# A change to a kernel

A Trainium2 kernel in raw Bass. Each change is traced through the code before it is run; then its result is given, and at the end why.

## The inputs

From the reference program:

~~~python
D_MODEL = 1024
BATCH = 1
SEQ = 1024
DEPTH = 2
GRID_W = 64
CTX_LEN = 256
N_MIXERS = 3
Q_BLOCK = 128
ROPE_THETA = 10000.0
NORM_EPS = 1e-6
GQA_HEAD_DIM = 128
GQA_HEADS = D_MODEL // GQA_HEAD_DIM
GQA_KV_HEADS = GQA_HEADS // 4
GQA_GROUP = GQA_HEADS // GQA_KV_HEADS
GQA_WIDTH = GQA_HEADS * GQA_HEAD_DIM
GQA_KV_WIDTH = GQA_KV_HEADS * GQA_HEAD_DIM
GQA_PROJ = 2 * GQA_WIDTH + 2 * GQA_KV_WIDTH
NA_HEAD_DIM = 64
NA_HEADS = D_MODEL // NA_HEAD_DIM
NA_WIDTH = NA_HEADS * NA_HEAD_DIM
NA_KH = 8
NA_KW = 16
NA_PROJ = 4 * NA_WIDTH
MLA_HEADS = 8
MLA_Q_LORA = 512
MLA_KV_LORA = 256
MLA_NOPE = 128
MLA_ROPE = 64
MLA_V = 128
MLA_WIDTH = MLA_HEADS * MLA_V
MLA_PROJ = MLA_Q_LORA + MLA_KV_LORA + MLA_ROPE + MLA_WIDTH
kernel_name = 'hybrid_gqa_natten_mla_prefix_dit'
_drawn_inputs = setup_inputs
def setup_inputs(seed: int = 0) -> dict:
    key = jax.random.key(seed)
    ks = jax.random.split(key, 24)
    f32 = jnp.float32
    D = D_MODEL
    n_a = len(range(0, DEPTH, N_MIXERS))
    n_b = len(range(1, DEPTH, N_MIXERS))
    n_c = len(range(2, DEPTH, N_MIXERS))
    def dense(k, shape):
        return jax.random.normal(k, shape, f32) * shape[-2] ** -0.5
    def gain(k, shape):
        return 1.0 + 0.05 * jax.random.normal(k, shape, f32)
    return {
        'x': jax.random.normal(ks[0], (BATCH, SEQ, D), f32),
        'c': jax.random.normal(ks[1], (BATCH, D), f32),
        'ctx': jax.random.normal(ks[2], (BATCH, CTX_LEN, D), f32),
        'c_ctx': jax.random.normal(ks[3], (D,), f32),
        'mod_w': 0.5 * dense(ks[4], (DEPTH, D, 3 * D)),
        'mod_b': 0.01 * jax.random.normal(ks[5], (DEPTH, 3 * D), f32),
        'norm_g': gain(ks[6], (DEPTH, D)),
        'final_g': gain(ks[7], (D,)),
        'ga_w_in': dense(ks[8], (n_a, D, GQA_PROJ)),
        'ga_q_g': gain(ks[9], (n_a, GQA_HEAD_DIM)),
        'ga_k_g': gain(ks[10], (n_a, GQA_HEAD_DIM)),
        'ga_w_out': dense(ks[11], (n_a, GQA_WIDTH, D)),
        'na_w_in': dense(ks[12], (n_b, D, NA_PROJ)),
        'na_rpb': 0.1 * jax.random.normal(ks[13], (n_b, NA_HEADS, 2 * NA_KH - 1, 2 * NA_KW - 1), f32),
        'na_w_out': dense(ks[14], (n_b, NA_WIDTH, D)),
        'mla_w_in': dense(ks[15], (n_c, D, MLA_PROJ)),
        'mla_q_g': gain(ks[16], (n_c, MLA_Q_LORA)),
        'mla_kv_g': gain(ks[17], (n_c, MLA_KV_LORA)),
        'mla_w_uq': dense(ks[18], (n_c, MLA_Q_LORA, MLA_HEADS * (MLA_NOPE + MLA_ROPE))),
        'mla_w_ukv': dense(ks[19], (n_c, MLA_KV_LORA, MLA_HEADS * (MLA_NOPE + MLA_V))),
        'mla_w_out': dense(ks[20], (n_c, MLA_WIDTH, D)),
    }
def setup_inputs(seed=0):
    import zlib
    import numpy as np
    out = dict(_drawn_inputs(seed))
    spreads = {}
    factors = {'ctx': 3.382, 'mod_b': 8.0, 'norm_g': 8.0, 'ga_q_g': 8.0, 'ga_k_g': 8.0, 'na_rpb': 8.0}
    for name, (base, spread) in spreads.items():
        noise = np.random.default_rng([zlib.crc32(name.encode()), seed]).standard_normal(out[name].shape)
        drawn = base * np.exp(spread * noise) if base else spread * noise
        out[name] = __import__('jax').numpy.asarray(drawn.astype(out[name].dtype))
    for name, factor in factors.items():
        out[name] = (out[name] * factor).astype(out[name].dtype)
    return out
~~~

## The kernel

This version passes the check below. Parts that the changes do not touch are left out, as marked.

~~~python
from contextlib import ExitStack, contextmanager
import numpy as np
import concourse.bass as bass
from concourse import mybir
ALU = mybir.AluOpType
ACT = mybir.ActivationFunctionType
F32 = mybir.dt.float32
F32R = mybir.dt.float32r
AX = mybir.AxisListType.X
P = 128
D = 1024
KT = D // P
NCTX, NLAT = 256, 1024
T = NCTX + NLAT
TT = T // P
CT = NCTX // P
GRID_W = 64
# ... lines 18 to 20 left out
QH, KVH = 8, 2
GROUP = QH // KVH
NH, ND = 16, 64
KH, KW = 8, 16
# ... lines 25 to 27 left out
STRIPS, HALVES = 4, 2
STRIP_W, KEY_W = GRID_W // STRIPS, 2 * KW
STRIP_KEYS = ROWS * KEY_W
# ... lines 31 to 36 left out
PAIRS = NH // 2
# ... lines 38 to 70 left out
    def sb(self, name, shape, dt=F32):
        size = int(np.prod(shape[1:])) * 4
        size = (size + 63) // 64 * 64
        for r in self.free:
            if r[0] + size <= r[1]:
                at = r[0]
                r[0] += size
                return self.nc.alloc_sbuf_tensor_at(name, shape, dt, offset=at)
        raise ValueError(f"{name}: {size} bytes in {self.free}")
# ... lines 80 to 97 left out
    def scope(self, *ranges):
        keep = self.stack, self.free
        self.free = [[self.BASE + int(a * 1024), self.BASE + int(b * 1024)] for a, b in ranges]
        with ExitStack() as inner:
            self.stack = inner
            yield
        self.stack, self.free = keep
# ... lines 105 to 161 left out
        self.loaded = [c.sem(f"fw_loaded{half}_{tag}") for half in range(2)]
# ... lines 163 to 176 left out
        self.io, self.consts, self.mod, self.cols, self.banks = io, consts, mod, cols, banks
        self.row, self.w, self.halves = rows, bufs, halves
        self.loaded = [c.sem(f"wside_loaded{tag}_{i}") for i in range(len(bufs))]
        self.mm, self.rows, self.turned, self.colsd, self.gains = (c.sem(f"{x}{tag}") for x in (
            "side_mm", "side_rows", "side_turned", "side_cols", "side_gains"))
    def load(self, sp, g):
        half, n = g % 2, len(self.w)
# ... lines 184 to 186 left out
        at = j * D + b * 512
# ... lines 188 to 190 left out
        u, half, n = g // 2, g % 2, len(self.w)
# ... lines 192 to 214 left out
        at = KT * j + 4 * b
# ... lines 216 to 226 left out
def norm_and_first_projections(c, io, consts, xt, hi, lo, mod, cols, first, wbuf, qk, kd, khi, klo, vhi, vlo, inv, q_split, w):
# ... lines 228 to 230 left out
    NQK, N = QH + KVH, QH + KVH + KT
    G0, V0 = (QH + KVH + KVH) * HD, (QH + KVH) * HD
    RING = 6
    with c.scope(AREA_SCRATCH):
        work, stage = c.sb("qk_work", [P, 2, T]), c.sb("g_stage", [P, 2, T])
# ... lines 236 to 271 left out
        loaded, w_hi, w_lo, mm = (c.sem(x) for x in ("w_loaded", "w_hi", "w_lo", "mm_done"))
# ... lines 273 to 287 left out
        with c.block() as block:
# ... lines 289 to 528 left out
            def _(dve):
                def low(n):
                    half = slice((n % 2) * P, (n % 2 + 1) * P)
# ... lines 532 to 641 left out
def bias_space(sp, io, kind, spaced):
    shift = (0, -8, -16)[kind]
    for c in range(STRIP_W):
        k0 = (max(c - 8, 0), c, min(8 + c, 16))[kind]
        at = k0 + shift - c + GRID_W - 1
# ... lines 647 to 680 left out
def grouped_attention(c, io, consts, qk, khi, klo, vhi, vlo, inv_qk, q_split, wa, w_out):
# ... lines 682 to 686 left out
    with c.scope(AREA_H, (170, 171)):
# ... lines 688 to 698 left out
        S, TB, O = c.ps("S", [P, S_RING, 512]), c.ps("TB", [P, 2, 512]), c.ps("O", [P, 512])
# ... lines 700 to 703 left out
        td, hid, lod = c.sem("g_turned"), c.sem("g_pt_hi"), c.sem("g_pt_lo")
        pvd, od, gl = c.sem("g_pv"), c.sem("g_out"), c.sem("g_gate_in")
        filled, spaced, tabled = c.sem("bias_filled"), c.sem("bias_spaced"), c.sem("bias_tabled")
        def pt(p):
            q = p % GQA_N
            half = slice((q % 2) * P, (q % 2) * P + P)
# ... lines 710 to 729 left out
        with c.block() as block:
# ... lines 731 to 809 left out
            def _(dve):
# ... lines 811 to 828 left out
                def low(h, p, k):
# ... lines 830 to 865 left out
            def _(act):
# ... lines 867 to 870 left out
                def exps(h, p, k):
# ... lines 872 to 875 left out
                    act.activation(prob[:, p % 5, a:a + n], S[:, score_bank(p, k), 0:n], ACT.Exp,
                                   bias=nm[:, p % 5:p % 5 + 1],
                                   scale=q_scale(h - 1, p) if p < 0 else q_scale(h, p),
# ... lines 879 to 909 left out
            def _(pool):
# ... lines 911 to 915 left out
                def gate(h, gr):
# ... lines 917 to 919 left out
                    at_least(pool, gl, 1, 16 * head, 15)
# ... lines 921 to 945 left out
DIRECT = 2
NP2 = len(PAIRS2)
def pair_ops(j):
    if j < DIRECT:
        return ["A11", "A12", "A21", "A22"]
    return ["A11", "S1", "S2", "A12", "S3", "S4", "A22"] + (["A21"] if PAIRS2[j][0] == "k" else [])
OP0 = [sum(len(pair_ops(i)) for i in range(j)) for j in range(NP2 + 1)]
NOPS = OP0[NP2]
OP_OF = [(j, r, name) for j in range(NP2) for r, name in enumerate(pair_ops(j))]
SLOTS = 5
def pair_blocks(j):
    return [(0, 0), (0, 1), (1, 0), (1, 1)] if j < DIRECT else [(0, 0), (1, 1), (0, 1), (1, 0)]
def split_block(j, i, f):
    return 4 * sum(kind != "g" for kind, _ in PAIRS2[:j]) + pair_blocks(j).index((i, f))
# ... lines 960 to 962 left out
    before = sum(4 if kind == "k" else 2 for kind, _ in PAIRS2[:j])
# ... lines 964 to 971 left out
def out_and_second_projections(c, io, consts, mod, qk, hi, lo, wa, w1, keys, bias0, w_out, w, w_out1):
    nc = c.nc
    ORDER = [*range(CT, TT), *range(CT)]
    N = TT
    wa_hi, wa_lo = wa
    w1_hi, w1_lo = w1
    with c.scope((171.5, 203.5)):
        w1_raw = c.sb("w_last_raw", [P, KT, D])
    with c.scope((128, 138)):
        vstage, gate1 = c.sb("v2_stage", [P, 3, 512], F32R), c.sb("gate1_row", [P, D])
    with c.scope((152, 168)):
        o_hi = c.sb("o_hi", [P, 2, KT, P], F32R)
        gate, scaled = c.sb("gate_row", [P, D]), c.sb("h_rows", [P, KT, P])
    with c.scope((203, 203.5)):
        ss, root, inv = c.sb("x1_sums", [P, N]), c.sb("x1_root", [P, N]), c.sb("x1_inv", [P, N])
    with c.scope((120, 152)):
        wb_hi, wb_lo = c.sb("w_out_hi_b", [P, 4, D], F32R), c.sb("w_out_lo_b", [P, 4, D], F32R)
    with c.scope((136, 152)):
        wb_raw = c.sb("w_out_raw_b", [P, 4, D])
    with c.scope(AREA_H):
        hi_x = c.sb("x_in_h", [P, KT, T])
    with c.scope(AREA_H):
        h_unused, lo_raw = c.sb("h_hi_raw", [P, KT, T]), c.sb("h_lo_raw", [P, KT, T])
    with c.scope((80, 120)):
        o_lo = c.sb("o_lo", [P, KT, T], F32R)
    with c.scope((80, 120)):
# ... lines 998 to 1003 stand in the diff
        t4_raw = c.sb("t4_raw", [P, 4, 512])
    with c.scope((120, 136)):
        t1_hi, t1_lo = c.sb("t1_hi", [P, 4, 512], F32R), c.sb("t1_lo", [P, 4, 512], F32R)
    with c.scope((128, 136)):
        t1_raw = c.sb("t1_raw", [P, 4, 512])
    with c.scope((162, 178)):
        raws = [c.sb(f"w2_raw{i}", [P, KT, 256]) for i in (1, 0)][::-1]
    with c.scope((178, 203)):
        whi, wlo = c.sb("w2_hi", [P, SLOTS, 4, P], F32R), c.sb("w2_lo", [P, SLOTS, 4, P], F32R)
        part16b, cstage = c.sb("part_p16b", [P, 512]), c.sb("k_ctx_stage", [P, 2, NCTX], F32R)
    with c.scope((188, 198)):
        wsum = c.sb("w2_sum", [P, SLOTS, 4, P])
    with c.scope((80, 128)):
# ... lines 1017 to 1023 stand in the diff
        gstage = c.sb("g2_stage", [P, 3, 2 * NLAT])
    part16 = [part16a, part16b]
    with c.scope():
# ... lines 1027 to 1035 left out
        mm, td, x1d, sqd, rtd, rcd, xnd = (c.sem(x) for x in (
            "o_mm", "gated", "x1_done", "x1_squared", "x1_rooted", "x1_recip", "x1_normed"))
        trd, scd, hid, lod = (c.sem(x) for x in ("h_turned", "h_scaled", "h2_hi", "h2_lo"))
        loaded, w2h, w2l, mm2 = [c.sem(f"w2_loaded{i}") for i in range(2)], c.sem("w2_hi_done"), c.sem("w2_lo_done"), c.sem("mm2")
# ... lines 1040 to 1042 left out
        t1h, t2h, t3h, t4h = (c.sem(f"t{i}_hi_done") for i in (1, 2, 3, 4))
        t1l, t2l, t3l, t4l = (c.sem(f"t{i}_lo_done") for i in (1, 2, 3, 4))
        kept, p16d, p165d, p167d = (c.sem(x) for x in ("p1_kept", "p16_done", "p165_done", "p167_done"))
        c11, c22, c12, c21 = (c.sem(x) for x in ("c11_done", "c22_done", "c12_done", "c21_done"))
        outh, outl, outg = c.sem("p2_hi_out"), c.sem("p2_lo_out"), c.sem("p2_gate_out")
        cmm, cth, ctl, cst = (c.sem(x) for x in ("k_ctx_mm", "k_ctx_hi", "k_ctx_lo", "k_ctx_stored"))
        stored = [c.sem(f"p2_stored{i}") for i in range(3)]
        vld = [c.sem(f"vw2_loaded{i}") for i in range(2)]
        vh, vl, vmm, voh, vout = (c.sem(x) for x in ("vw2_hi", "vw2_lo", "vmm2", "v2_hi", "v2_lo"))
# ... lines 1052 to 1062 left out
        def acc(n, b):
            return ps[:, 2 * (n % 2) + b, :]
        def halves(ap, b):
            return ap[:, 4 * b:4 * b + 4, :]
# ... lines 1067 to 1075 stand in the diff
        MOVING = {"A11": (part_of_h(hi, 0, 0), part_of_h(lo, 0, 0)), "A12": (part_of_h(hi, 1, 0), part_of_h(lo, 1, 0)),
                  "S4": (part_of_h(hi, 1, 1), part_of_h(lo, 1, 1)), "A22": (t4_hi, t4_lo), "S1": (t1_hi, t1_lo),
                  "S2": (t2_hi, t2_lo), "S3": (t3_hi, t3_lo)}
        BANK_RING = (0, 1, 3, 4, 5, 2)
        def bank(j, r):
            return ps[:, BANK_RING[(7 * (j - DIRECT) + r) % len(BANK_RING)], :]
        def direct_bank(j, i, f):
            return [[[6, 7], [0, 1]], [[3, 4], [5, 2]]][j][i][f]
        def block_source(j, i, f):
            if j < DIRECT:
                return ps[:, direct_bank(j, i, f), :]
            return {(0, 0): part1, (1, 1): part22, (0, 1): part165, (1, 0): part16[j % 2]}[i, f][:, :]
# ... lines 1088 to 1094 stand in the diff
            else:
                eng.wait_ge(outl, split_block(j, i, f) + 1)
        def v_stored_by(u):
            return sum(16 if o % TT < CT else 32 for o in range(u % 3, u, 3))
        def strips(ap):
            return ap.rearrange("p (r s c) -> p s r c", s=STRIPS, c=STRIP_W)
        def placed(ap, f):
            return ap.rearrange("p (s f r c) -> p f s r c", s=STRIPS, f=HALVES, c=STRIP_W)[:, f, :, :, :]
        def strip_keys(ap, s):
            return ap.rearrange("p (r w) -> p r w", w=GRID_W)[:, :, FIRST_COL[s]:FIRST_COL[s] + KEY_W]
        with c.block() as block:
            @block.sync
            def _(sp):
# ... lines 1108 to 1118 left out
                def first_weights():
                    sp.wait_ge(freed, 1)
                    for n in range(2):
                        half = slice(n * P, (n + 1) * P)
                        sp.dma_start(raws[0][:, :, half], w[:, half].rearrange("(k p) n -> p k n", p=P)).then_inc(first[n], 16)
                def spill():
                    sp.wait_ge(lod, N - CT)
                    for x, from_ in enumerate((hi, lo)):
                        sp.dma_start(io["b12"][x], part_of_h(from_, 0, 1).bitcast(F32)).then_inc(spilled, 16)
                def restore():
                    sp.wait_ge(mm2, OP0[NP2 - 1] + 5)
                    for x, to in enumerate((hi, lo)):
# ... lines 1131 to 1150 stand in the diff
                                 .rearrange("(k p) n -> p k n", p=P)).then_inc(vld[i % 2], 16)
                def store(j, i, f=None):
                    kind, m = PAIRS2[j][0], PAIRS2[j][1] + i
                    item = item_of(j, i, f or 0)
# ... lines 1155 to 1161 stand in the diff
                    else:
                        sp.wait_ge(outl, split_block(j, i, f) + 1)
# ... lines 1164 to 1170 stand in the diff
                            if kind == "q":
                                sp.dma_start(io["kq"][m, :, other, at + 512:at + 768].rearrange("s p n -> p s n"),
                                             from_).then_inc(stored[slot], 16)
                def store_ctx(j, i):
                    sp.wait_ge(ctl, 2 * keys_before(j) + i + 1)
                    for low in range(2):
                        for a in range(2):
                            sp.dma_start(io["kc"][PAIRS2[j][1] + i, 64 * low:64 * low + 64, a, :],
                                         cstage[64 * a:64 * a + 64, low, :].bitcast(F32)).then_inc(cst, 16)
                def v_store(u):
                    i, t = u // TT, u % TT
                    sp.wait_ge(vout, u + 1)
                    from_ = vstage[:, u % 3, :].bitcast(F32).rearrange("p (a n) -> p a n", a=2)
                    if t < CT:
                        sp.dma_start(io["vc"][2 * i:2 * i + 2, :, t, :].rearrange("a p n -> p a n"), from_).then_inc(vst[u % 3], 16)
                        return
                    for x in range(2):
                        row = 2 * (t - CT) + x
                        sp.dma_start(io["vd"][2 * i:2 * i + 2, row % 4, :, row // 4, :].rearrange("a c n -> c a n"),
                                     from_[GRID_W * x:GRID_W * x + GRID_W]).then_inc(vst[u % 3], 16)
                def last_weights(k):
                    if k == 0:
                        sp.wait_ge(mm2, NOPS)
# ... lines 1194 to 1199 stand in the diff
                    if j < DIRECT:
                        store(j, 1)
                    elif kind == "k":
                        store(j, 1, 1)
# ... lines 1204 to 1211 left out
                for n in range(N):
                    if n >= 1 and n + 4 < N:
                        sp.wait_ge(trd, n)
                        x_in(n + 4)
                    if n < NLAT // P:
# ... lines 1217 to 1220 left out
                for j in range(NP2):
                    if j:
                        rest_of(j - 1)
                    if j + 2 < NP2:
                        weights(j + 2)
                    if j < DIRECT:
                        store(j, 0)
                    if j == NP2 - 1:
# ... lines 1229 to 1233 left out
                rest_of(NP2 - 1)
                v_weights(1)
                v_weights(2)
                def first_inputs():
                    sp.wait_ge(vmm, 3 * TT)
                    sp.wait_ge(vl, 4)
# ... lines 1240 to 1256 left out
            def _(pe):
# ... lines 1258 to 1272 left out
                def step(n):
# ... lines 1274 to 1277 left out
                    for part in range(2):
                        for b in range(2):
# ... lines 1280 to 1288 left out
                            if part == 0 and b == 1 and n == N - 1:
# ... lines 1290 to 1295 left out
                    last.then_inc(mm, 1)
# ... lines 1297 to 1304 left out
                def direct(j, r):
                    o, i, half = OP0[j] + r, r // 2, r % 2
# ... lines 1307 to 1332 left out
                def product(j, r, name):
# ... lines 1334 to 1341 left out
                    if PAIRS2[j][0] == "k" and name[0] == "A":
                        i, half = int(name[1]) - 1, int(name[2]) - 1
                        begins = name in ("A11", "A22")
                        if begins:
                            if j == NP2 - KT // 2 and i == 0:
                                pe.wait_ge(lod, N)
# ... lines 1348 to 1354 left out
                    last.then_inc(mm2, 1)
# ... lines 1356 to 1360 left out
                def gate1_row():
                    pe.wait_ge(c21, NP2 - DIRECT)
# ... lines 1363 to 1366 left out
                for i in range(VB):
                    _, vwhi, vwlo = v_buffers(i)
                    pe.wait_ge(vl, i + 1)
                    for t in range(TT):
# ... lines 1371 to 1373 left out
                        elif V_RING[u] in (6, 7):
                            pe.wait_ge(ctl, 2 * keys_before(NP2) - 1 + u)
                        elif V_RING[u] == 0:
                            pe.wait_ge(c12, NP2 - DIRECT)
# ... lines 1378 to 1389 left out
            def _(act):
                def o_high(n):
                    if n >= 2:
                        act.wait_ge(mm, n - 1)
                    act.copy(o_hi[:, n % 2, :, :], qk[:, :, tokens(n)]).then_inc(ohd, 1)
                def w_high(k):
                    act.wait_ge(wl[k], 16)
                    act.copy(wb_hi[:, k, :], wb_raw[:, k, :]).then_inc(whd, 1)
                def gate_row(s):
                    act.wait_ge(gt, s + 1)
                    if s:
                        act.wait_ge(td, N - CT)
                    act.copy(gate[:, :], ps[:, 6:8, :].rearrange("p a n -> p (a n)")).then_inc(gd, 1)
                def norm(n):
# ... lines 1404 to 1406 left out
                    act.activation(root[:, n:n + 1], ss[:, n:n + 1], ACT.Sqrt, bias=consts["eps"][:, :],
                                   scale=1.0 / D).then_inc(rtd, 1)
                    act.wait_ge(rcd, n + 1)
                    act.activation(work(n), x_tile(n), ACT.Copy, scale=inv[:, n:n + 1]).then_inc(xnd, 1)
                def scale(n):
                    s = 1 if ORDER[n] < CT else 0
                    act.wait_ge(trd, n + 1)
                    if n:
                        act.wait_ge(lod, n)
                    for k in range(KT):
                        last = act.activation(scaled[:, k, :], ps[:, 4 + k // 4, (k % 4) * P:(k % 4 + 1) * P], ACT.Identity,
                                              scale=mod[:, 1, 8 + k, s:s + 1], bias=mod[:, 1, k, s:s + 1])
# ... lines 1419 to 1424 left out
                for n in range(N):
                    if n == N - CT - 1:
                        gate_row(1)
                    norm(n)
                    if n + 2 < N:
                        o_high(n + 2)
                    scale(n)
                def cast(o):
                    if o >= NOPS:
                        return
                    j, r, name = OP_OF[o]
                    if o >= SLOTS:
                        act.wait_ge(mm2, o - SLOTS + 1)
                    if name[0] == "A":
                        act.wait_ge(loaded[j % 2], 16 * ((j + 1) // 2))
                        from_ = operand(j, name)
                    else:
                        act.wait_ge(summed, combos_before(o) + 1)
                        from_ = wsum[:, o % SLOTS, :, :]
                    act.copy(whi[:, o % SLOTS, :, :], from_).then_inc(w2h, 1)
                def keep(j):
                    act.wait_ge(mm2, OP0[j] + 1)
                    if j > DIRECT:
                        consumed(act, j - 1, 0, 0)
                    act.copy(part1[:, :], bank(j, 0)).then_inc(kept, 1)
                def high(j, i, f):
                    kind = PAIRS2[j][0]
                    from_, slot = block_source(j, i, f), item_of(j, i, f) % 3
                    act.wait_ge(stored[slot], stored_by(item_of(j, i, f)))
                    if j < DIRECT:
# ... lines 1455 to 1469 stand in the diff
                    n = 2 * keys_before(j) + i
                    act.wait_ge(mm2, OP0[j] + (4 if i == 0 else 8))
                    if n:
                        act.wait_ge(cst, 64 * n)
# ... lines 1474 to 1479 stand in the diff
                act.wait_ge(t1s, 3)
                act.copy(t1_hi[:, :, :], t1_raw[:, :, :]).then_inc(t1h, 1)
                for j, r, name in OP_OF:
                    o, t, kind = OP0[j] + r, j - DIRECT, PAIRS2[j][0]
# ... lines 1484 to 1494 left out
                    if t >= 1:
                        if r == 0:
                            high(j - 1, 0, 1)
                            if PAIRS2[j - 1][0] == "k":
                                high_ctx(j - 1, 1)
                        if r == 1:
# ... lines 1501 to 1520 stand in the diff
                for u in range(VB * TT):
                    i, t = u // TT, u % TT
                    if t == 4 and i + 1 < VB:
                        v_high(i + 1)
                    if u == 3:
                        act.wait_ge(g1t, 1)
                        act.copy(gate1[:, :], ps[:, 4:6, :].rearrange("p a n -> p (a n)")).then_inc(g1d, 1)
# ... lines 1528 to 1530 left out
                    act.copy(vstage[:, u % 3, :].rearrange("p (a y z) -> p a y z", a=2, y=4)[:, :, 0:4:3, :],
                             ps[:, V_RING[u % len(V_RING)], 0:256].rearrange("p (a y z) -> p a y z", a=2, y=2)).then_inc(voh, 1)
            @block.vector
            def _(dve):
# ... lines 1535 to 1541 left out
                def residual(n):
                    dve.wait_ge(mm, n + 1)
                    if n in (0, N - CT):
# ... lines 1545 to 1555 left out
                def low(n):
                    dve.wait_ge(hid, n + 1)
                    dve.tensor_tensor(lo[:, :, tokens(n)], scaled[:, :, :], hi[:, :, tokens(n)], ALU.subtract).then_inc(lod, 1)
# ... lines 1559 to 1562 left out
                for n in range(N):
                    residual(n)
                    if n:
                        low(n - 1)
                    reciprocal(n)
                    if n + 2 < N:
                        o_low(n + 2)
                def t1_sum():
                    dve.wait_ge(lod, N - CT)
                    dve.tensor_tensor(t1_raw[:, :, :], part_of_h(hi, 0, 1), part_of_h(hi, 0, 0), ALU.subtract).then_inc(t1s, 1)
                    dve.wait_ge(t1s, 1)
                    dve.tensor_tensor(t1_raw[:, :, :], t1_raw[:, :, :], part_of_h(lo, 0, 1), ALU.add).then_inc(t1s, 1)
                    dve.wait_ge(t1s, 2)
                    dve.tensor_tensor(t1_raw[:, :, :], t1_raw[:, :, :], part_of_h(lo, 0, 0), ALU.subtract).then_inc(t1s, 1)
                    dve.wait_ge(t1s, 3)
                def t2_sum():
                    dve.wait_ge(trd, N)
                    for i in range(5):
                        dve.wait_ge(xs[i], 16 * (2 if i < 3 else 1))
                    dve.tensor_tensor(t2_raw[:, :, :], part_of_h(hi, 1, 1), t1_raw[:, :, :], ALU.subtract).then_inc(t2s, 1)
                    dve.wait_ge(t2s, 1)
                    dve.tensor_tensor(t2_raw[:, :, :], t2_raw[:, :, :], part_of_h(lo, 1, 1), ALU.add).then_inc(t2s, 1)
                    dve.wait_ge(t2s, 2)
                def t4_sum():
                    dve.tensor_tensor(t4_raw[:, :, :], part_of_h(hi, 1, 0), t2_raw[:, :, :], ALU.subtract).then_inc(t4s, 1)
                    dve.wait_ge(t4s, 1)
                    dve.tensor_tensor(t4_raw[:, :, :], t4_raw[:, :, :], part_of_h(lo, 1, 0), ALU.add).then_inc(t4s, 1)
                def t3_sum():
                    dve.wait_ge(spilled, 32)
                    dve.wait_ge(mm2, 7)
                    dve.tensor_tensor(t3_raw, t2_raw[:, :, :], part_of_h(hi, 0, 0), ALU.subtract).then_inc(t3s, 1)
                    dve.wait_ge(t3s, 1)
                    dve.tensor_tensor(t3_raw, t3_raw, part_of_h(lo, 0, 0), ALU.subtract).then_inc(t3s, 1)
                    dve.wait_ge(t3s, 2)
                def t_low(to, raw, high, highs, lows):
                    dve.wait_ge(highs, 1)
                    dve.tensor_tensor(to, raw, high, ALU.subtract).then_inc(lows, 1)
                def w_low2(o):
                    if o < OP0[1] or o >= NOPS:
                        return
                    j, r, name = OP_OF[o]
                    dve.wait_ge(w2h, o - OP0[1] + 1)
                    if name in ("S1", "S3"):
                        dve.wait_ge(summed, combos_before(o) + 2)
                    from_ = operand(j, name) if name[0] == "A" else wsum[:, o % SLOTS, :, :]
                    dve.tensor_tensor(wlo[:, o % SLOTS, :, :], from_, whi[:, o % SLOTS, :, :], ALU.subtract).then_inc(w2l, 1)
                def add16(j):
                    t = j - DIRECT
                    dve.wait_ge(mm2, OP0[j] + 3)
# ... lines 1612 to 1619 left out
                def add11(j):
                    dve.wait_ge(mm2, OP0[j] + 4)
                    dve.tensor_tensor(part1[:, :], bank(j, 3), part1[:, :], ALU.add).then_inc(c11, 1)
                def add22(j):
                    t = j - DIRECT
                    dve.wait_ge(mm2, OP0[j] + 5)
# ... lines 1626 to 1630 left out
                def add12(j):
                    dve.wait_ge(mm2, OP0[j] + 6)
                    dve.tensor_tensor(part165[:, :], bank(j, 5), part165[:, :], ALU.add).then_inc(c12, 1)
                def add21(j):
                    dve.wait_ge(mm2, OP0[j] + 7)
                    dve.wait_ge(p167d, j - DIRECT + 1)
                    dve.tensor_tensor(part16[j % 2][:, :], bank(j, 6), part16[j % 2][:, :], ALU.add).then_inc(c21, 1)
                def block_low(j, i, f):
                    kind = PAIRS2[j][0]
                    if kind == "g":
# ... lines 1641 to 1647 stand in the diff
                                out=placed(low_, f)[:, s], in0=strips(from_)[:, s], scalar=ND ** -0.5,
                                in1=placed(high_, f)[:, s], op0=ALU.mult, op1=ALU.subtract)
                        else:
                            to, minus = (x[:, 256 * s:256 * s + 256].rearrange("p (r w) -> p r w", w=KEY_W)
                                         for x in (low_, high_))
                            last = dve.tensor_tensor(to, strip_keys(from_, s), minus, ALU.subtract)
                    last.then_inc(outl, 1)
                def low_ctx(j, i):
                    dve.wait_ge(cth, 2 * keys_before(j) + i + 1)
                    dve.tensor_tensor(cstage[:, 1, :], ps[:, 6 + i, 0:NCTX], cstage[:, 0, :], ALU.subtract).then_inc(ctl, 1)
                def v_low(i):
                    dve.wait_ge(vh, i + 1)
                    vr, vwhi, vwlo = v_buffers(i)
# ... lines 1661 to 1675 stand in the diff
                            block_low(j, 0, 1)
                    else:
                        if r == 3:
                            add16(j)
# ... lines 1680 to 1687 left out
                    if 0 < j <= DIRECT and r == 0:
# ... lines 1689 to 1694 left out
                        if r == 1:
                            if PAIRS2[j - 1][0] == "k":
                                low_ctx(j - 1, 1)
                            block_low(j - 1, 1, 0)
# ... lines 1699 to 1709 stand in the diff
                block_low(NP2 - 1, 1, 0)
                for u in range(VB * TT):
                    i, t = u // TT, u % TT
                    if t == 6 and i + 1 < VB:
                        v_low(i + 1)
# ... lines 1715 to 1720 left out
            def _(pool):
# ... lines 1722 to 1726 left out
                def split(n):
                    half = slice(n * P, (n + 1) * P)
                    from_ = raws[0][:, :, half]
                    to = [x[:, 2 * n:2 * n + 2, :, :].rearrange("p a k q -> p (a k) q") for x in (whi, wlo)]
                    pool.wait_ge(first[n], 16)
                    pool.tensor_copy(to[0], from_).then_inc(firsth, 1)
                    pool.wait_ge(firsth, n + 1)
                    pool.tensor_tensor(to[1], from_, to[0], ALU.subtract).then_inc(firstl, 1)
                    pool.wait_ge(firstl, n + 1)
                def combine(o):
# ... lines 1737 to 1739 left out
                    pool.wait_ge(mm2, o - SLOTS + 1)
                    pool.wait_ge(loaded[j % 2], 16 * ((j + 1) // 2))
# ... lines 1742 to 1749 left out
                    if name == "S4":
                        pool.tensor_tensor(to, operand(j, "A12"), operand(j, "A22"), ALU.subtract).then_inc(halfsum, 1)
                        pool.wait_ge(halfsum, j - DIRECT + 1)
                        pool.tensor_tensor(to, to, before, ALU.add).then_inc(summed, 1)
                for n in range(N - CT):
                    high(n)
                for n in range(CT):
                    split(n)
                    high(N - CT + n)
                for o in range(NOPS):
# ... lines 1760 to 1773 left out
def neighbourhood_and_out(c, io, consts, keys, bias0, w_hi, w_lo):
    nc = c.nc
    with c.scope((0, 80), (112, 134.5)):
# ... lines 1777 to 1786 left out
        half = consts["silu_pad"][:, :, :].rearrange("p k n -> p (k n)")
        x, work, gain = c.sb("x_strip", [P, D]), c.sb("x_work", [P, D]), c.sb("final_gain", [P, D])
        nm, sums, rec, ss, root, rinv = (consts["selector"][:, 8 * i:8 * i + 8] for i in range(6))
    with c.scope():
        S, TB = c.ps("nS", [P, 2, 512]), c.ps("nTB", [P, 2, 512])
        O, acc = c.ps("nO", [P, 2, 512]), c.ps("nacc", [P, 2, 512])
        gl, zero = c.sem("gain_in"), c.sem("bias_zeroed")
        qkl, vl = [c.sem(f"qk_in{i}") for i in range(2)], [c.sem(f"v_in{i}") for i in range(2)]
        bl = [c.sem(f"bias_in{i}") for i in range(3)]
        qkd, mxd, expd, recd, td, hid, lod = (c.sem(x_) for x_ in (
# ... lines 1797 to 1813 left out
        def key_pieces(p):
            _, i, a, f, slot = place(p)
# ... lines 1816 to 1832 left out
        with c.block() as block:
            @block.sync
            def _(sp):
# ... lines 1836 to 1840 left out
                def kq_in(u):
                    s, i, slot = u // PAIRS, u % PAIRS, u % 2
# ... lines 1843 to 1845 left out
                def vg_in(u):
                    s, i, slot = u // PAIRS, u % PAIRS, u % 2
# ... lines 1848 to 1869 left out
            def _(pe):
                def scores(p):
                    s, i, a, f, slot = place(p)
# ... lines 1873 to 1876 left out
                    at = 2 * STRIP_KEYS + 256 * a + f * P
# ... lines 1878 to 1893 left out
                def product(gr, second):
                    _, _, a, _, slot = place(2 * gr)
                    hi, lo = (t[:, gr % 2, :, :].rearrange("p j q -> p (j q)") for t in (pthi, ptlo))
                    to = O[:, gr % 2, 0:256]
                    if not second:
# ... lines 1899 to 1902 left out
                        for r in range(2):
                            at = (2 * gr + r) % 8
# ... lines 1905 to 1943 left out
            def _(act):
# ... lines 1945 to 1964 left out
                def norm(tile):
# ... lines 1966 to 1970 left out
                    act.activation(root[:, tile:tile + 1], ss[:, tile:tile + 1], ACT.Sqrt, bias=consts["eps"][:, :],
                                   scale=1.0 / D).then_inc(rtd, 1)
# ... lines 1973 to 2010 left out
            def _(dve):
                def biggest(p):
# ... lines 2013 to 2022 left out
                    dve.tensor_tensor_reduce(out=prob[:, p % 3, :], in0=S_(512 - NCTX, NKEYS), in1=bias[gr % SETS][:, f, :],
                                             scale=-1.0, scalar=3e38, op0=ALU.add, op1=ALU.min,
# ... lines 2025 to 2028 left out
                def low(p, k):
# ... lines 2030 to 2076 left out
            def _(pool):
                for i in range(1, SETS):
                    pool.memset(bias[i][:, :, 0:NCTX], 0.0).then_inc(zero, 1)
                for gr in range(STEPS // 2):
                    s, i, a, _, slot = place(2 * gr)
# ... lines 2082 to 2102 left out
def backbone(nc, io, stop=None):
# ... lines 2104 to 2169 left out
    io, in_map = {}, {}
# ... lines 2171 to 2174 left out
        io[name] = nc.dram_tensor(f"in_{name}", a.shape, _mybir.dt.from_np(a.dtype), kind="ExternalInput").ap()
# ... lines 2176 to 2179 left out
~~~

## The check

Each version is built for the chip and then run in the instruction-level simulator with its race detector on. The run must end, and the outputs must be finite and agree with the reference within bounds. A version can fail by a data race, a semaphore race, a deadlock, NaN or inf, wrong values, a read of memory that it has not written, or a refusal by the build. The simulator fills memory that was never written with NaN and refuses most reads of bytes that still belong to an earlier tile. The race detector takes semaphore waits and drains, with what follows from them, as order. Queue order serves between TensorE's matmuls and transposes, except in the row-tile case below; on another engine it does not order a compute instruction's write after an earlier compute instruction's read, whatever the distance. It also counts as data races, when nothing orders them, two engines on one PSUM bank and 32-partition quadrant, reads included; two matmuls from different row tiles of one tiling mode into one bank and quadrant; and two Pool instructions in which different Q7 cores both read or both write the same 16 partitions, the cores being counted from each operand's start partition. A wait on an engine's compute instruction covers its earlier compute instructions. Most reads of SBUF or PSUM bytes last written under another tensor's name are refused, padding included.

## Change 1, to the kernel above

~~~diff
--- before.py
+++ after.py
@@ -998,6 +998,8 @@
         t2_hi, t2_lo = c.sb("t2_hi", [P, 4, 512], F32R), c.sb("t2_lo", [P, 4, 512], F32R)
         t4_hi, t4_lo = c.sb("t4_hi", [P, 4, 512], F32R), c.sb("t4_lo", [P, 4, 512], F32R)
         part1, part165, part22, part16a = (c.sb(f"part_{x}", [P, 512]) for x in ("p1", "p165", "c22", "p16a"))
+    with c.scope((146, 154)):
+        raw_first = c.sb("w2_raw_first", [P, KT, 256])
     with c.scope((88, 96)):
         t2_raw = c.sb("t2_raw", [P, 4, 512])
     with c.scope((104, 112)):
@@ -1017,7 +1019,6 @@
         vhi0, vlo0 = c.sb("wv_hi0", [P, KT, 256], F32R), c.sb("wv_lo0", [P, KT, 256], F32R)
         vraw1, vhi1, vlo1 = c.sb("wv_raw1", [P, KT, 256]), c.sb("wv_hi1", [P, KT, 256], F32R), c.sb("wv_lo1", [P, KT, 256], F32R)
         vraw0 = c.sb("wv_raw0", [P, KT, 256])
-    vw = [(vraw0, vhi0, vlo0), (vraw1, vhi1, vlo1)]
     with c.scope((138, 162)):
         stage = c.sb("p2_stage", [P, 3, 2 * NLAT], F32R)
     with c.scope((138, 162)):
@@ -1067,9 +1068,12 @@
         def columns(j):
             kind, m = PAIRS2[j]
             return {"q": 0, "k": D, "g": 3 * D}[kind] + m * P
+        PLACE = (0, 2, 1)
+        def raw_of(j):
+            return raw_first if j == 1 else raws[j % 2]
         def operand(j, name):
             i, half = int(name[1]) - 1, int(name[2]) - 1
-            return raws[j % 2][:, 4 * half:4 * half + 4, i * P:(i + 1) * P]
+            return raw_of(j)[:, 4 * half:4 * half + 4, i * P:(i + 1) * P]
         def part_of_h(x, half, f):
             return x[:, 4 * half:4 * half + 4, NCTX + 512 * f:NCTX + 512 * f + 512]
         t3_hi, t3_lo, t3_raw = (part_of_h(x, 0, 1) for x in (hi, lo, lo_raw))
@@ -1088,7 +1092,7 @@
         VB = D // 256
         V_RING = (6, 7, 0, 1, 2, 3)
         def v_buffers(i):
-            return vw[i % 2]
+            return ([raws[0], vraw0, vraw1, vraw0][i], *[(vhi0, vlo0), (vhi1, vlo1)][i % 2])
         def consumed(eng, j, i, f):
             if PAIRS2[j][0] == "g":
                 eng.wait_ge(outg, gate_block(j, i, f) + 1)
@@ -1131,20 +1135,22 @@
                         sp.dma_start(part_of_h(to, 0, 1).bitcast(F32), io["b12"][x]).then_inc(restored, 16)
                 def weights(j):
                     if j == 1:
-                        sp.wait_ge(lod, N)
+                        sp.wait_ge(mm, N)
                     elif j == 2:
                         sp.wait_ge(firstl, 2)
+                    elif j == 3:
+                        sp.wait_ge(lod, N)
                     else:
                         sp.wait_ge(w2l, OP0[j - 1] - OP0[1])
                     at = columns(j)
-                    sp.dma_start(raws[j % 2][:, :, :], w[:, at:at + 256].rearrange("(k p) n -> p k n", p=P)).then_inc(loaded[j % 2], 16)
+                    sp.dma_start(raw_of(j)[:, :, :], w[:, at:at + 256].rearrange("(k p) n -> p k n", p=P)).then_inc(loaded[j % 2], 16)
                 def v_weights(i):
                     if i == 0:
-                        sp.wait_ge(mm2, OP0[NP2 - 1] + 3)
+                        sp.wait_ge(w2l, OP0[NP2 - 1] - OP0[1])
                     elif i == 1:
+                        sp.wait_ge(mm2, OP0[NP2 - 1] + 2)
+                    elif i == 2:
                         sp.wait_ge(mm2, NOPS)
-                        sp.wait_ge(c12, NP2 - DIRECT)
-                        sp.wait_ge(outl, split_block(NP2 - 1, 1, 0) + 1)
                     else:
                         sp.wait_ge(vl, i - 1)
                     sp.dma_start(v_buffers(i)[0][:, :, :], w[:, 2 * D + 256 * i:2 * D + 256 * i + 256]
@@ -1155,7 +1161,7 @@
                     slot = item % 3
                     if kind == "g":
                         sp.wait_ge(outg, max(gate_block(j, i, x) for x in range(2)) + 1)
-                        sp.dma_start(io["gl"][m, :, :], gstage[:, slot, 0:NLAT]).then_inc(stored[slot], 16)
+                        sp.dma_start(io["gl"][m, :, :], gstage[:, PLACE[slot], 0:NLAT]).then_inc(stored[slot], 16)
                         return
                     if kind == "q":
                         sp.wait_ge(outl, max(split_block(j, i, x) for x in range(2)) + 1)
@@ -1164,7 +1170,7 @@
                     for low in range(2):
                         for a in range(2):
                             rows, other = slice(64 * low, 64 * low + 64), slice(64 * (1 - low), 64 * (1 - low) + 64)
-                            from_ = stage[64 * a:64 * a + 64, slot, low * NLAT:low * NLAT + NLAT].bitcast(F32)
+                            from_ = stage[64 * a:64 * a + 64, PLACE[slot], low * NLAT:low * NLAT + NLAT].bitcast(F32)
                             at = 2 * STRIP_KEYS + 256 * a if kind == "q" else STRIP_KEYS * a + 256 * f
                             from_ = from_.rearrange("p (s n) -> p s n", s=STRIPS)
                             sp.dma_start(io["kq"][m, :, rows, at:at + 256].rearrange("s p n -> p s n"), from_).then_inc(stored[slot], 16)
@@ -1194,6 +1200,7 @@
                         for i in range(3):
                             sp.wait_ge(stored[i], stored_by(len(ITEM_DMAS) + (i - len(ITEM_DMAS)) % 3))
                         sp.wait_ge(cst, 64 * 2 * keys_before(NP2))
+                        sp.wait_ge(vl, 1)
                     sp.dma_start(w1_raw[:, k, :], w_out1[k * P:(k + 1) * P, :]).then_inc(w1l[k], 16)
                 def rest_of(j):
                     kind = PAIRS2[j][0]
@@ -1455,15 +1462,17 @@
                         act.wait_ge(mm2, OP0[j] + 2 * i + 2)
                         if j == 0:
                             act.wait_ge(td, N)
+                        elif i == 0:
+                            act.wait_ge(w2l, OP0[2] - OP0[1])
                     else:
                         act.wait_ge({(0, 0): c11, (1, 1): c22, (0, 1): c12, (1, 0): c21}[i, f], j - DIRECT + 1)
                     if kind == "q":
-                        act.activation(placed(stage[:, slot, 0:NLAT], f), strips(from_), ACT.Copy, scale=ND ** -0.5).then_inc(outh, 1)
+                        act.activation(placed(stage[:, PLACE[slot], 0:NLAT], f), strips(from_), ACT.Copy, scale=ND ** -0.5).then_inc(outh, 1)
                     elif kind == "g":
-                        act.activation(placed(gstage[:, slot, 0:NLAT], f), strips(from_), ACT.Silu).then_inc(outg, 1)
+                        act.activation(placed(gstage[:, PLACE[slot], 0:NLAT], f), strips(from_), ACT.Silu).then_inc(outg, 1)
                     else:
                         for s in range(STRIPS):
-                            last = act.copy(stage[:, slot, 256 * s:256 * s + 256].rearrange("p (r w) -> p r w", w=KEY_W),
+                            last = act.copy(stage[:, PLACE[slot], 256 * s:256 * s + 256].rearrange("p (r w) -> p r w", w=KEY_W),
                                             strip_keys(from_, s))
                         last.then_inc(outh, 1)
                 def high_ctx(j, i):
@@ -1474,6 +1483,8 @@
                     act.copy(cstage[:, 0, :], ps[:, 6 + i, 0:NCTX]).then_inc(cth, 1)
                 def v_high(i):
                     act.wait_ge(vld[i % 2], 16 * (i // 2 + 1))
+                    if i == 0:
+                        act.wait_ge(mm2, OP0[NP2 - 1] + 3)
                     if i > 1:
                         act.wait_ge(vmm, (i - 1) * TT)
                     act.copy(v_buffers(i)[1][:, :, :], v_buffers(i)[0][:, :, :]).then_inc(vh, 1)
@@ -1501,20 +1512,18 @@
                             high(j - 1, 1, 0)
                     if kind == "k" and r == 5:
                         high_ctx(j, 0)
-                    if o == 0:
+                    cast(o + 4)
+                    if o == NOPS - 4:
+                        v_high(0)
+                    if o == 2:
                         act.wait_ge(t2s, 2)
                         act.copy(t2_hi[:, :, :], t2_raw[:, :, :]).then_inc(t2h, 1)
-                    if o == 1:
-                        cast(4)
-                    if o >= 1:
-                        cast(o + 4)
-                    if o == 2:
+                    if o == 4:
                         act.wait_ge(t4s, 2)
                         act.copy(t4_hi[:, :, :], t4_raw[:, :, :]).then_inc(t4h, 1)
                     if o == 7:
                         act.wait_ge(t3s, 2)
                         act.copy(t3_hi, t3_raw).then_inc(t3h, 1)
-                v_high(0)
                 high(NP2 - 1, 0, 1)
                 high_ctx(NP2 - 1, 1)
                 high(NP2 - 1, 1, 0)
@@ -1641,7 +1650,7 @@
                         return
                     slot, from_ = item_of(j, i, f) % 3, block_source(j, i, f)
                     dve.wait_ge(outh, split_block(j, i, f) + 1)
-                    high_, low_ = stage[:, slot, 0:NLAT], stage[:, slot, NLAT:2 * NLAT]
+                    high_, low_ = stage[:, PLACE[slot], 0:NLAT], stage[:, PLACE[slot], NLAT:2 * NLAT]
                     for s in range(STRIPS):
                         if kind == "q":
                             last = dve.scalar_tensor_tensor(
@@ -1661,15 +1670,8 @@
                     dve.tensor_tensor(vwlo[:, :, :], vr[:, :, :], vwhi[:, :, :], ALU.subtract).then_inc(vl, 1)
                 t1_sum()
                 low(N - 1)
-                t2_sum()
-                t_low(t1_lo[:, :, :], t1_raw[:, :, :], t1_hi[:, :, :], t1h, t1l)
                 for j, r, name in OP_OF:
                     o, t, kind = OP0[j] + r, j - DIRECT, PAIRS2[j][0]
-                    if o == 1:
-                        t4_sum()
-                    if o == 6:
-                        t3_sum()
-                        t_low(t2_lo[:, :, :], t2_raw[:, :, :], t2_hi[:, :, :], t2h, t2l)
                     if t < 0:
                         if r == 2:
                             block_low(j, 0, 0)
@@ -1699,11 +1701,21 @@
                     if kind == "k" and r == 6:
                         low_ctx(j, 0)
                     w_low2(o + 3)
+                    if o == 1:
+                        t2_sum()
+                    if o == 2:
+                        t_low(t1_lo[:, :, :], t1_raw[:, :, :], t1_hi[:, :, :], t1h, t1l)
                     if o == 3:
-                        t_low(t4_lo[:, :, :], t4_raw[:, :, :], t4_hi[:, :, :], t4h, t4l)
+                        t4_sum()
+                    if o == 6:
+                        t3_sum()
+                        t_low(t2_lo[:, :, :], t2_raw[:, :, :], t2_hi[:, :, :], t2h, t2l)
                     if o == 8:
                         t_low(t3_lo, t3_raw, t3_hi, t3h, t3l)
-                v_low(0)
+                    if o == 9:
+                        t_low(t4_lo[:, :, :], t4_raw[:, :, :], t4_hi[:, :, :], t4h, t4l)
+                    if o == NOPS - 3:
+                        v_low(0)
                 add21(NP2 - 1)
                 block_low(NP2 - 1, 0, 1)
                 low_ctx(NP2 - 1, 1)
~~~

### Trace

1. Hunks, in order.
   - `raw_first`, 8 KiB, is added at 146-154.
   - `vw` is removed.
   - `PLACE = (0, 2, 1)` and `raw_of` are added, and `operand` goes through `raw_of`.
   - `v_buffers` takes its raws from raws[0], vraw0, vraw1, vraw0.
   - `weights` has new waits for j = 1 and j = 3. `v_weights` has new waits for i = 0, 1, 2.
   - `stage`/`gstage` are indexed by `PLACE[slot]` in store, high and block_low.
   - `last_weights` gains a wait on `vl`.
   - `high` gains a wait on `w2l` for j = 1, i = 0.
   - `v_high(0)` gains a wait on `mm2` and moves into the ACT loop at o = NOPS-4.
   - ACT casts and the t2/t4 copies move. The DVE t-sums, t-lows and `v_low(0)` move.

2. Constants. Pairs 0 and 1 are direct (4 ops each). If the four key pairs are last (`NP2 - KT // 2`), j = 2..7 take 7 ops and j = 8..11 take 8. OP0[2] = 8, OP0[8] = 50, OP0[11] = 74, NOPS = 82, NP2 = 12.

3. Bytes of `raw_first`. KT*256*4 = 8192 bytes, so 146-154 is filled exactly. Under it lie wb_lo/wb_raw (136-152), the first 2 KiB of o_hi (152-160) and stage place 1 (146-154; each place is 2048*4 = 8 KiB from 138). Can the DMA of weights(1) overwrite live data? `sp.wait_ge(mm, N)` follows the last projection matmul, the last reader of wb_lo and o_hi. Their writers precede through the PE's own waits. Nothing printed shares those bytes otherwise. Closed.

4. Stage place 1. Items run 0,1 (j=0) and 2,3 (j=1). Item 0 goes to place 0, item 1 to slot 1 = place 2 (154-162), item 2 to slot 2 = place 1. The first writer over raw_first is therefore high(1,0,·). The new `act.wait_ge(w2l, OP0[2] - OP0[1])` asks for 4, meaning w_low2(4..7) are finished. Those waited on w2h for casts 4..7, so ACT's and DVE's reads of raw_first both precede. Closed. Item 1 now lands on o_hi and gate bytes 160-162. ACT has already passed `act.wait_ge(td, N)` at j = 0, which follows the PE reads and the residual's gate reads. Every printed indexing of the two stage tensors uses PLACE, in the writer, the low part and the store alike.

5. Can that new wait deadlock? w_low2(7) sits at DVE o = 4 and needs cast(7), at ACT o = 3. It follows the block_low work of pair 0. high(1,0,·) also waits for mm2 >= 6, so it belongs at o = 5 or 6. Its line is left out, but nothing printed makes DVE o <= 4 wait for it.

6. `loaded[1]` receives weights(1) and weights(3). Could both be in flight, letting 16 be met by a mixture, now that weights(3) waits only for `lod`? SP runs rest_of(0) first: store(0,1) waits outl for pair 0, i = 1. That needs ACT's high(0,1,·), which waits mm2 >= 4 and appears after cast(4) at o = 0. cast(4) waits loaded[1] >= 16. So weights(1) has fully arrived before weights(3) is issued. The Trainium skill's DMA page warns that two DMAs in flight on one semaphore let intermediate counts pass; this chain avoids that.

7. weights(3) writes raws[1] = 162-170, over gate (to 164) and scaled (164-168). `lod, N` follows DVE low(N-1), which waited hid for the other reader of scaled; the residual's gate reads precede it on DVE. raws[1] has no earlier weight. weights(4) and weights(5) wait for w2l through pairs 2 and 3, so their old readers are finished.

8. Casts. `cast(o + 4)` from o = 0 issues cast(4), cast(5), ... once each. cast(4) takes the unused slot 4. cast(5) waits mm2 >= 1 before overwriting slot 0. w2h still counts from op 4, as w_low2 expects.

9. The t chain. t1_raw and t1_lo share 128-136; t2_raw/t2_lo share 88-96; t4_raw/t4_lo share 104-112. Does an early low destroy a raw still needed?
   - t2_sum at o = 1 reads t1_raw and waits t2s 1 and 2; the t1 low follows at o = 2 after t1h.
   - t4_sum at o = 3 reads t2_raw; its first subtraction is waited through t4s 1.
   - t3_sum at o = 6 reads t2_raw, waits t3s 1, and only then does the t2 low overwrite it, after t2h.
   - t4 low at o = 9 waits t4h, and ACT took that copy after t4s 2. This also orders the second t4_sum write.
   
   Reads by another engine are covered by the high semaphores.

10. Cross waits in that chain. ACT o = 2 waits t2s 2, produced at DVE o = 1, which needs only cast(4) plus trd and xs. ACT o = 4 waits t4s 2, produced at DVE o = 3, which needs cast(6) (ACT o = 2) and the pair-0 high blocks. ACT o = 7 waits t3s 2 from DVE o = 6, which needs mm2 >= 7 and so w_low2(6) at DVE o = 3. PE first uses t1, t2, t3, t4 at ops 9, 10, 12, 14. DVE's o = 9 t4 low precedes its first add16 at o = 11, so no circle appears. The exact PE waits are left out.

11. V weights 0. raws[0] is last used by pair 10; `w2l >= 74 - 4 = 70` covers its casts and lows, and the S4 combine through `summed`. v_high(0) writes vhi0 = 80-88, the t2_hi bytes. t2 is last used by S2 at op 76, and the new wait asks mm2 >= 77. v_low(0) writes vlo0 over t2_lo after vh 1. Closed.

12. Does ACT at o = 78 stall a producer? cast(81) was at o = 77 and w_low2(81) at DVE o = 78, both before the new V work, so PE has its weights. SP's call of v_weights(0) is in left-out lines under `if j == NP2 - 1`. Its new threshold is not later than the old mm2 >= 77 in dependence: w_low2(73) is at DVE o = 70.

13. V weights 1..3. vraw0 (120-128) lies on t1_hi, last read by S1 at op 75; mm2 >= 76 covers it. vraw1 (96-104) lies on t4_hi, last read by A22 at op 80; mm2 >= 82 covers it. The third load reuses vraw0 after vl >= 2. last_weights covers 171.5-203.5, hence raws[0] from 171.5; the added vl >= 1 closes its read by v_low(0).

14. The removed c12 and outl waits protected vlo1 (112-120), which lies on part1, part165, part22 and part16a. v_weights(1) follows `rest_of(NP2 - 1)`, the final printed call for the stores of pair 11. store waits outl for its block; block (1,0) is index 3, the last, and DVE does it last. If rest_of stores it, as the last place left to do so, all part reads precede vld[1], then vh 2, then v_low(1). That line is left out. It also gives mm2 >= 81 before vhi1 covers t4_lo, and puts vld[0] >= 16 before v_weights(2) uses the same semaphore.

15. Weighing. No printed line yields a race, a circle or an unwritten read. The riskiest new access is the high part of item 2 over raw_first, closed by `act.wait_ge(w2l, OP0[2] - OP0[1])`. The remaining doubt is the left-out SP ordering near the tail. The forecast is a pass.

Verdict before the run: it passes the check (chance of passing: 77 in 100).

### Result

The version passed the check. It also gave the right result on a Trainium2 chip.

## Why change 1 passed

A near version failed with a data race:

~~~text
RaceCondition: Single-core race (core 0)
WRITE(w2_raw_first_8819) without proper synchronization with prior op WRITE(q_rows_62) that updates x_in4 to 32, but this WRITE only waited on x_in4 >= 16. Both are SDMA packets (numbered per (queue, engine) ring, over the whole run, in the order their producers registered them): prior is packets on HWDGE queue of SP (qSPDynamicHW) engines 0,1,2,3,4,5,6,7,8,9,10,11,12,13,14,15 (#218 on engine 0); current is packets on HWDGE queue of SP (qSPDynamicHW) engines 0,1,2,3,4,5,6,7,8,9,10,11,12,13,14,15 (#226 on engine 0): same ring (engine 0), but no packet from #218 up to (not including) #226 carrie [cut]
[cut]
~~~

From that version to this one (the hunks that bear on the fault; 3 others are left out):

~~~diff
--- before.py
+++ after.py
@@ -999,5 +999,5 @@
         t4_hi, t4_lo = c.sb("t4_hi", [P, 4, 512], F32R), c.sb("t4_lo", [P, 4, 512], F32R)
         part1, part165, part22, part16a = (c.sb(f"part_{x}", [P, 512]) for x in ("p1", "p165", "c22", "p16a"))
-    with c.scope((112, 120)):
+    with c.scope((146, 154)):
         raw_first = c.sb("w2_raw_first", [P, KT, 256])
     with c.scope((88, 96)):
@@ -1069,4 +1069,5 @@
             kind, m = PAIRS2[j]
             return {"q": 0, "k": D, "g": 3 * D}[kind] + m * P
+        PLACE = (0, 2, 1)
         def raw_of(j):
             return raw_first if j == 1 else raws[j % 2]
@@ -1462,13 +1463,15 @@
                         if j == 0:
                             act.wait_ge(td, N)
+                        elif i == 0:
+                            act.wait_ge(w2l, OP0[2] - OP0[1])
                     else:
                         act.wait_ge({(0, 0): c11, (1, 1): c22, (0, 1): c12, (1, 0): c21}[i, f], j - DIRECT + 1)
                     if kind == "q":
-                        act.activation(placed(stage[:, slot, 0:NLAT], f), strips(from_), ACT.Copy, scale=ND ** -0.5).then_inc(outh, 1)
+                        act.activation(placed(stage[:, PLACE[slot], 0:NLAT], f), strips(from_), ACT.Copy, scale=ND ** -0.5).then_inc(outh, 1)
                     elif kind == "g":
-                        act.activation(placed(gstage[:, slot, 0:NLAT], f), strips(from_), ACT.Silu).then_inc(outg, 1)
+                        act.activation(placed(gstage[:, PLACE[slot], 0:NLAT], f), strips(from_), ACT.Silu).then_inc(outg, 1)
                     else:
                         for s in range(STRIPS):
-                            last = act.copy(stage[:, slot, 256 * s:256 * s + 256].rearrange("p (r w) -> p r w", w=KEY_W),
+                            last = act.copy(stage[:, PLACE[slot], 256 * s:256 * s + 256].rearrange("p (r w) -> p r w", w=KEY_W),
                                             strip_keys(from_, s))
                         last.then_inc(outh, 1)
~~~

The riskiest access is the early load of pair 1's weights, which `weights(1)` issues after only `sp.wait_ge(mm, N)`. Its bytes must be free once the last projection matmul is done. At `c.scope((146, 154))` they cover the end of `wb_lo` and the first 2 KiB of `o_hi`, both read by that projection, so `mm, N` fits.

The near version put `raw_first` at 112 to 120. There the message shows the load meeting an earlier DMA write under the name `q_rows`, which brings `x_in4` to 32, while the load's chain holds only `x_in4 >= 16`. That write is likely `x_in(9)`, the last `x_in(n + 4)`. A matmul count does not say that load has landed. Sharing a ring did not order these two DMAs: the message finds both on one ring and still reports the race, and the Trainium skill's DMA page says that the order a kernel author has is the completion semaphore.

The move brings a new neighbour, `stage`, whose middle place is 146 to 154. `PLACE = (0, 2, 1)` sends items 0 and 1 to 138-146 and 154-162. Item 2 reaches `raw_first` only after `act.wait_ge(w2l, OP0[2] - OP0[1])`, that is 4 low parts, so pair 1's casts and subtractions have read it. No run shows the move without these two lines.

The trace in hindsight. The forecast was right. Steps 3 and 4 decided it: the bytes under 146-154 and the `w2l` wait of 4. Step 3 named the reason that fails in the near version's place, though it never asked about the `x_in` loads.

Step 13 holds: its "third load" is the third of V weights 1..3, that is i = 3, and with the buffers raws[0], vraw0, vraw1, vraw0 that load reuses `vraw0` after `vl` reaches 2.

Steps 5, 6, 10, 12 and 14 rested on left-out lines: the places of some `high` calls, SP's call of `v_weights(0)`, PE's waits, and the tail of `rest_of`. The pass settles in the simulator the doubt over `vlo1` and the removed `c12` and `outl` waits; the chip run gave the right result.

To carry over. When a DMA load is issued earlier into reused SBUF, check that its wait covers the landing of every earlier DMA into those bytes as well as the compute readers. Then check the first later writer of the same bytes against the load's last reader.
